# A change to a kernel

A Trainium2 kernel in Tile. Each change is traced through the code before it is run; then its result is given, and at the end why.

## The inputs

From the reference program:

~~~python
D_MODEL = 1024
BATCH = 1
SEQ = 1024
DEPTH = 1
CTX_LEN = 256
GRID_W = 64
MLA_HEADS = 8
NOPE_DIM = 64
ROPE_DIM = 32
V_DIM = 64
QK_DIM = NOPE_DIM + ROPE_DIM
Q_LORA = 256
KV_LORA = 128
MLA_WIDTH = MLA_HEADS * V_DIM
F_GROUPS = 4
F_GROUP_DIM = 128
F_WIDTH = F_GROUPS * F_GROUP_DIM
D_MIX = MLA_WIDTH + F_WIDTH
IN_SPLITS = (Q_LORA, KV_LORA, ROPE_DIM, MLA_WIDTH, F_WIDTH, F_WIDTH)
D_IN = sum(IN_SPLITS)
ROPE_BASE = 10000.0
Q_BLOCK = 128
LN_EPS = 1e-6
DEEPNORM_ALPHA = (2.0 * DEPTH) ** 0.25
DEEPNORM_BETA = (8.0 * DEPTH) ** -0.25
kernel_name = "hybrid_mla_fnet_prefix_block"
_drawn_inputs = setup_inputs
def setup_inputs(seed: int = 0) -> dict:
    key = jax.random.key(seed)
    ks = jax.random.split(key, 20)
    f32 = jnp.float32
    nrm = lambda k, shape, s: jax.random.normal(k, shape, f32) * s
    return {
        "x": nrm(ks[0], (BATCH, SEQ, D_MODEL), 1.0),
        "c": nrm(ks[1], (BATCH, D_MODEL), 1.0),
        "ctx": nrm(ks[2], (BATCH, CTX_LEN, D_MODEL), 1.0),
        "c_ctx": nrm(ks[3], (D_MODEL,), 1.0),
        "w_ada": nrm(ks[4], (DEPTH, D_MODEL, 3 * D_MODEL), 0.5 * D_MODEL ** -0.5),
        "b_ada": nrm(ks[5], (DEPTH, 3 * D_MODEL), 0.02),
        "w_in": nrm(ks[6], (DEPTH, D_MODEL, D_IN), D_MODEL ** -0.5),
        "b_in": nrm(ks[7], (DEPTH, D_IN), 0.02),
        "q_norm_g": 1.0 + nrm(ks[8], (DEPTH, Q_LORA), 0.02),
        "w_q_up": nrm(ks[9], (DEPTH, Q_LORA, MLA_HEADS * QK_DIM), Q_LORA ** -0.5),
        "kv_norm_g": 1.0 + nrm(ks[10], (DEPTH, KV_LORA), 0.02),
        "w_kv_up": nrm(ks[11], (DEPTH, KV_LORA, MLA_HEADS * (NOPE_DIM + V_DIM)), KV_LORA ** -0.5),
        "w_fourier": nrm(ks[12], (DEPTH, F_WIDTH, F_WIDTH), F_WIDTH ** -0.5),
        "b_fourier": nrm(ks[13], (DEPTH, F_WIDTH), 0.02),
        "w_out": nrm(ks[14], (DEPTH, D_MIX, D_MODEL), DEEPNORM_BETA * D_MIX ** -0.5),
        "b_out": nrm(ks[15], (DEPTH, D_MODEL), 0.02),
        "post_ln_g": 1.0 + nrm(ks[16], (DEPTH, D_MODEL), 0.02),
        "post_ln_b": nrm(ks[17], (DEPTH, D_MODEL), 0.02),
    }
def setup_inputs(seed=0):
    import zlib
    import numpy as np
    out = dict(_drawn_inputs(seed))
    spreads = {}
    factors = {'ctx': 8.0,
     'c_ctx': 8.0,
     'b_ada': 8.0,
     'b_in': 8.0,
     'q_norm_g': 8.0,
     'w_q_up': 8.0,
     'kv_norm_g': 8.0,
     'w_kv_up': 3.114,
     'b_fourier': 64.0,
     'b_out': 22.193,
     'post_ln_g': 7.963,
     'post_ln_b': 8.226}
    for name, (base, spread) in spreads.items():
        noise = np.random.default_rng([zlib.crc32(name.encode()), seed]).standard_normal(out[name].shape)
        drawn = base * np.exp(spread * noise) if base else spread * noise
        out[name] = __import__('jax').numpy.asarray(drawn.astype(out[name].dtype))
    for name, factor in factors.items():
        out[name] = (out[name] * factor).astype(out[name].dtype)
    return out
~~~

## The kernel

This version passes the check below. Parts that the changes do not touch are left out, as marked.

~~~python
import math
from contextlib import ExitStack
import numpy as np
import concourse.bass as bass
import concourse.tile as tile
from concourse import mybir
from concourse.masks import make_identity
from concourse._compat import with_exitstack
F32 = mybir.dt.float32
F32R = mybir.dt.float32r
F16 = mybir.dt.float16
I32 = mybir.dt.int32
AF = mybir.ActivationFunctionType
ALU = mybir.AluOpType
AX = mybir.AxisListType
ET = mybir.EngineType
PSUM = bass.MemoryType.PSUM
P = 128
D = 1024
T = 1024
TC = 256
HEADS = 8
QK = 96
EPS = 1e-6
ALPHA = 2.0 ** 0.25
SCALE = 1.0 / math.sqrt(QK)
# ... lines 27 to 34 stand in the diff
LO_CUTS = (((0, 1280, 'p'),), ((0, 1280, 'p'),))
# ... lines 36 to 50 stand in the diff
BP = False
BQ = {"0": False, "1": True, "v": "v"}['0']
BV = False
BACC = {'dynamic_dma_scratch_size': int('1024')}
LIFT = 15.0 * math.log(2.0)
@with_exitstack
def tile_hybrid_block(ctx: ExitStack, tc: tile.TileContext, a, out, dbg=None):
    nc = tc.nc
    const = ctx.enter_context(tc.tile_pool(name="const", bufs=1))
    big = ctx.enter_context(tc.tile_pool(name="big", bufs=NU4))
    small = ctx.enter_context(tc.tile_pool(name="small", bufs=2))
    def u4(shape, dt, name):
        return big.tile(shape, dt, tag="u4", name=name)
    def u5(shape, dt, name):
        return pools["e"].tile(shape, dt, tag="E", name=name, bufs=EB)
    pools = {}
    def tr(name):
        return pools["tr"].tile([P, 512], F32, tag="tr", name=name)
    def split(hi, lo, src, eng=None):
        nc.gpsimd.tensor_scalar(out=hi, in0=src, scalar1=1.0, scalar2=0.0, op0=ALU.mult, op1=ALU.add)
        (eng or nc.vector).tensor_tensor(out=lo, in0=src, in1=hi.bitcast(F32), op=ALU.subtract)
    rest = []
    def hi_v(hi, lo, src):
        nc.vector.tensor_scalar(out=hi, in0=src, scalar1=1.0, scalar2=0.0, op0=ALU.mult, op1=ALU.add)
        rest.append((hi, lo, src))
    def lo_v():
        hi, lo, src = rest.pop()
        nc.vector.tensor_tensor(out=lo, in0=src, in1=hi.bitcast(F32), op=ALU.subtract)
    def value(hi):
        return hi.bitcast(F32) if hi.dtype == F32R else hi
    def split_ps(hi, lo, ps, scale=None):
        if scale is None:
            nc.scalar.activation(out=hi, in_=ps, func=AF.Copy)
            nc.vector.tensor_tensor(out=lo, in0=ps, in1=value(hi), op=ALU.subtract)
        else:
            nc.scalar.activation(out=hi, in_=ps, func=AF.Copy, scale=scale)
            nc.vector.scalar_tensor_tensor(out=lo, in0=ps, scalar=scale, in1=value(hi),
                                           op0=ALU.mult, op1=ALU.subtract)
    def rsqrt(y, v, n):
        hv = small.tile([P, n], F32, tag="rs_v", name="rs_v")
        t = small.tile([P, n], F32, tag="rs_t", name="rs_t")
        nc.scalar.activation(out=t, in_=v, func=AF.Sqrt, bias=eps)
        nc.vector.tensor_scalar(out=hv, in0=v, scalar1=EPS, scalar2=-0.5, op0=ALU.add, op1=ALU.mult)
        nc.vector.reciprocal(out=y, in_=t)
        if n == 1:
            nc.vector.scalar_tensor_tensor(out=t, in0=y, scalar=hv, in1=y, op0=ALU.mult, op1=ALU.mult)
        else:
            nc.vector.tensor_tensor(out=t, in0=y, in1=y, op=ALU.mult)
            nc.vector.tensor_tensor(out=t, in0=t, in1=hv, op=ALU.mult)
        nc.vector.scalar_tensor_tensor(out=y, in0=t, scalar=1.5, in1=y, op0=ALU.add, op1=ALU.mult)
# ... lines 101 to 105 left out
    def dump(name, ap):
        if dbg is not None and name in dbg:
            nc.sync.dma_start(out=dbg[name], in_=ap)
    def mm3(ps, pairs, start=True):
        n = len(pairs)
        for i, (sh, sl, mh, ml) in enumerate(pairs):
            nc.tensor.matmul(ps, lhsT=sh, rhs=mh, start=(start and i == 0), stop=False)
            nc.tensor.matmul(ps, lhsT=sh, rhs=ml, start=False, stop=False)
            nc.tensor.matmul(ps, lhsT=sl, rhs=mh, start=False, stop=(i == n - 1))
# ... lines 115 to 121 left out
    ident = const.tile([P, P], F32, name="ident")
    make_identity(nc, ident)
    sel4 = const.tile([P, 4], F32, name="sel4")
    nc.vector.tensor_tensor(out=sel4[:, 0:2], in0=ident[:, 0:2], in1=ident[:, 32:34], op=ALU.add)
    nc.vector.tensor_tensor(out=sel4[:, 2:4], in0=ident[:, 64:66], in1=ident[:, 96:98], op=ALU.add)
    tr_ctx, ps_ctx, start_ctx = ExitStack(), ExitStack(), ExitStack()
    pools["tr"] = tr_ctx.enter_context(tc.tile_pool(name="ps_tr", bufs=3, space=PSUM, reuse_waits="tile"))
    pools["mm"] = ps_ctx.enter_context(tc.tile_pool(name="ps_mm", bufs=5, space=PSUM, reuse_waits="tile"))
    init = start_ctx.enter_context(tc.tile_pool(name="init", bufs=int("18"), reuse_waits="tile"))
    sc32 = init.tile([P, 8, 32], F32, tag="sc32", name="sc32", bufs=1)
    nc.vector.memset(sc32, 0.0)
    nc.scalar.activation(out=sc32[:, :, 0:2], in_=cc.rearrange("p (k t) -> p k t", t=2), func=AF.Silu)
    def i4(shape, name):
        return init.tile(shape, F32, tag="i4", name=name)
    def mm(name):
        return pools["mm"].tile([P, 512], F32, tag="mm", name=name)
    x_t = [None] * 8
    def load_x(t):
        x_t[t] = i4([P, D], f"x{t}")
        nc.sync.dma_start(out=x_t[t], in_=a["x"][t * P:(t + 1) * P, :])
    w_in = a["w_in"].rearrange("(k p) c -> p k c", p=P)
    class WBlock:
        def __init__(self, col, late=False):
            self.late, self.col, self.hi, self.lo, self.raw = late, col, [None] * 8, [None] * 8, [None] * 2
# ... lines 146 to 148 left out
        def load_half(self, kh):
            raw = i4([P, 4, 256], f"wr{self.col}_{kh}") if self.late else u4([P, 4, 256], F32, f"wr{self.col}_{kh}")
            nc.sync.dma_start(out=raw, in_=w_in[:, 4 * kh:4 * kh + 4, self.col:self.col + 256])
            self.raw[kh] = raw
        def split(self, kh, act=False, k0=0, k1=4):
            if k0 == 0:
                self.parts = (u4([P, 4, 256], F32R, f"wh{self.col}_{kh}"),
                              u4([P, 4, 256], F32R, f"wl{self.col}_{kh}"))
            hi, lo = self.parts
            (split_ps if act else split)(hi[:, k0:k1], lo[:, k0:k1], self.raw[kh][:, k0:k1])
            for k in range(k0, k1):
                self.hi[4 * kh + k] = hi[:, k, :]
                self.lo[4 * kh + k] = lo[:, k, :]
    class WPack:
        def __init__(self, col):
            self.col, self.raw = col, {}
            self.blocks = [WBlock(col + 256 * b) for b in range(3)]
        def load(self, kh, i):
            raw = self.raw[kh, i] = u4([P, 4, 256], F32, f"wr{kh}{i}")
            for k in range(4):
                b0, b1 = max(0, 4 * i - 3 * k), min(3, 4 * i + 4 - 3 * k)
                if b0 < b1:
                    p0 = 3 * k + b0 - 4 * i
                    nc.sync.dma_start(out=raw[:, p0:p0 + b1 - b0, :].rearrange("p b c -> p (b c)"),
                                      in_=w_in[:, 4 * kh + k, self.col + 256 * b0:self.col + 256 * b1])
        def split(self, kh, i, how=None, p0=0, p1=4):
            if p0 == 0:
                self.parts = (u4([P, 4, 256], F32R, f"wh{kh}{i}"), u4([P, 4, 256], F32R, f"wl{kh}{i}"))
            hi, lo = self.parts
            (how or split)(hi[:, p0:p1], lo[:, p0:p1], self.raw[kh, i][:, p0:p1])
            for p in range(p0, p1):
                k, b = divmod(4 * i + p, 3)
                self.blocks[b].hi[4 * kh + k] = hi[:, p, :]
                self.blocks[b].lo[4 * kh + k] = lo[:, p, :]
    mod = const.tile([P, 8, 4], F32, name="mod")
    w_mod = a["w_ada"].rearrange("(k p) (s c) -> p k s c", p=P, s=3)
    GROUPS = [(i,) for i in range(8)]
    ada, ada_ps, ada_rows = {}, {}, {}
    def load_group(g):
# ... lines 188 to 190 left out
        for k0 in range(0, 8, kk):
            w = i4([P, kk, 2, n], f"wada{g}_{k0}")
            for j in range(2):
                nc.sync.dma_start(out=w[:, :, j], in_=w_mod[:, k0:k0 + kk, j, c0:c0 + n])
            for i in range(kk):
                ada[g, k0 + i] = w[:, i]
    def ada_mms(g):
        n = P * len(GROUPS[g])
        ps = ada_ps[g] = tr(f"ada{g}")
# ... lines 200 to 204 left out
        row = small.tile([P, 256], F32, tag="h", name="row", bufs=4)
        nc.scalar.activation(out=row[:, 0:n], in_=ps[:, 0:n], func=AF.Copy)
        ada_rows[g] = row
    def ada_out(g):
        row, pt, m = ada_rows[g], ada_ps[g][:, 256:264], len(GROUPS[g])
        for i in range(m):
            nc.tensor.matmul(pt[:, 4 * i:4 * i + 4], lhsT=row[:, i * P:(i + 1) * P], rhs=sel4, start=True, stop=True)
        pv = pt[:, 0:4 * m].rearrange("p (i j) -> p i j", j=4)
        d0 = GROUPS[g][0]
        dts = slice(d0, d0 + m)
        nc.vector.tensor_tensor(out=mod[:, dts, 0:2], in0=pv[:, :, 0:2],
                                in1=bada[:, d0:d0 + m].unsqueeze(2).to_broadcast([P, m, 2]), op=ALU.add)
        nc.vector.scalar_tensor_tensor(out=mod[:, dts, 2:4], in0=pv[:, :, 2:4], scalar=1.0,
                                       in1=bada[:, 8 + d0:8 + d0 + m].unsqueeze(2).to_broadcast([P, m, 2]),
                                       op0=ALU.add, op1=ALU.add)
# ... lines 220 to 238 left out
    def modulate(tiles, dt, which, hi, lo):
        n = len(tiles) * P
        pt = tr(f"h{which}_{dt}")
# ... lines 242 to 252 left out
    def fm_mms(ps, w, m, half, ks, parts=range(3)):
        cs = slice(m * P, (m + 1) * P)
# ... lines 255 to 260 left out
    def x_tr(half, dt, ts=range(4)):
        if ts[0] == 0:
            xps[half, dt] = tr(f"x{half}_{dt}")
        pt = xps[half, dt]
        for t in ts:
            nc.tensor.transpose(pt[:, t * P:(t + 1) * P], x_t[4 * half + t][:, dt * P:(dt + 1) * P], ident)
    def x_out(half, dt):
        if (half, dt // 2) not in xnT:
            shape, name = [P, 2, 512], f"xnT{half}{dt // 2}"
# ... lines 270 to 291 left out
    def fin(half, dt, gs, parts=range(3)):
# ... lines 293 to 298 left out
    def fin_out(half, g):
        ps, hs, bias = fps[g, half], slice(512 * half, 512 * half + 512), bfm[:, 4 + g:5 + g]
# ... lines 301 to 436 left out
    def load_wt():
        for k2 in range(4):
            raw = i4([P, 2, 416], f"wtr{k2}")
            nc.sync.dma_start(out=raw, in_=w_in[:, 2 * k2:2 * k2 + 2, 0:416])
            wtr.append(raw)
    for b in range(1, 4):
# ... lines 443 to 450 left out
        else:
            for k2 in range(4):
                hi = u4([P, 2, 416], F32R, f"wth{k2}")
                lo = u4([P, 2, 416], F32R, f"wtl{k2}")
# ... lines 455 to 504 left out
    def normalise(t0, t1):
# ... lines 506 to 515 left out
        for t in range(t0, t1, 2):
            src, dst = psb[t // 2][:, :, 384:416], kr[:, t:t + 2, 64:96]
# ... lines 518 to 521 left out
    def latents_t(hf):
        cs = slice(512 * hf, 512 * hf + 512)
        for kt in range(2):
            pt = tr(f"qt{kt}{hf}")
# ... lines 526 to 528 left out
        pt = tr(f"ckt{hf}")
# ... lines 530 to 540 left out
    for kt in range(2):
        raw = u4([P, 768], F32, f"wqr{kt}")
        nc.sync.dma_start(out=raw, in_=a["w_q_up"][kt * P:(kt + 1) * P, :])
        hi = u4([P, 768], F32R, f"wqh{kt}")
        lo = u4([P, 768], F32R, f"wql{kt}")
# ... lines 546 to 585 left out
    def q_mms(t, hg):
        sl = slice(t * P, (t + 1) * P)
        ps = mm(f"qup{t}{hg}")
        cs = slice(384 * hg, 384 * hg + 384)
# ... lines 590 to 598 left out
    with tc.manual_schedule(engines={ET.PE}):
# ... lines 600 to 604 left out
        pt = tr("cktc")
# ... lines 606 to 610 left out
        pools["e"] = mid_ctx.enter_context(tc.tile_pool(name="epool", bufs=2, reuse_waits="tile"))
        qpool = mid_ctx.enter_context(tc.tile_pool(name="qpool", bufs=2, reuse_waits="tile"))
        q_sb = [qpool.tile([P, 4, 8, QK], F32, tag="q", name=f"q_sb{i}") for i in range(2)]
        def tables(nm, NK):
            tabs = []
            for ty in range(2):
                raw = u4([P, 4, NK], F32, f"{nm}r{ty}")
                nc.sync.dma_start(out=raw, in_=a[nm][ty])
                hi, lo = u4([P, 4, NK], F32R, f"{nm}h{ty}"), u4([P, 4, NK], F32R, f"{nm}l{ty}")
# ... lines 620 to 650 left out
    def evac(hi, lo, ps, pool, scale=None):
# ... lines 652 to 670 left out
    def build_kt(pair, c, pool):
        ms = slice(pair * P, (pair + 1) * P)
        n = 512 if c < 2 else 256
        pt = tr(f"kt{pair}{c}")
        src = ((ck_hi[:, 512 * c:512 * c + 512], ck_lo[:, 512 * c:512 * c + 512]) if c < 2
               else (ckc[:, 0, :], ckc[:, 1, :]))
        mm3(pt[:, 0:n], [(wk[:, 0, ms], wk[:, 1, ms], *src)])
        for e in range(2):
            s = (2 * pair + e) % NSET
            if c < 2:
                hi, lo = KTh[s][0:64, 512 * c:512 * c + 512], KTl[s][0:64, 512 * c:512 * c + 512]
            else:
                hi, lo = KTc[s][0:64, 0, :], KTc[s][0:64, 1, :]
            evac(hi, lo, pt[64 * e:64 * e + 64, 0:n], pool)
    V = {}
    def build_v(grp, i2, pool):
        if grp == 0 and i2 % 2 == 0:
            V[grp, i2 // 2] = u4([P, 2, 2, 4, 2, 64], F16, f"V{grp}{i2}")
        elif i2 == 0:
# ... lines 690 to 692 left out
        pt = tr(f"v{grp}{i2}")
        for i in range(2):
            mm3(pt[:, 256 * i:256 * i + 256],
# ... lines 696 to 698 left out
        evac(vt[:, :, 0, :], vt[:, :, 1, :], pt.rearrange("p (a c) -> p a c", c=64), pool)
    QTs = {}
    def build_qt(h, half, pool):
        pt = tr(f"qh{h}{half}")
        for i in range(4):
            nc.tensor.transpose(pt[0:QK, i * P:(i + 1) * P], q_sb[h // 4][:, h % 4, 4 * half + i, :], ident)
        QT = u4([P, 2, 512], F32R, f"QT{h}{half}")
        evac(QT[0:QK, 0, :], QT[0:QK, 1, :], pt[0:QK, :], pool, -SCALE)
        QTs[h, half] = QT
    NSET = 3
    KTh, KTl, KTc = [], [], []
    def key_rope():
        for s in range(NSET):
            KTh.append(u4([P, T], F32R, f"KTh{s}"))
            KTl.append(u4([P, T], F32R, f"KTl{s}"))
            if s == 0:
                c0 = u4([P, 2, 2, TC], F32R, "KTc0")
        KTc.extend([c0[:, 0], c0[:, 1], ckc_k1[:, 1]])
        for hf in range(3):
            n = 4 if hf < 2 else 2
            pt = tr(f"krt{hf}")
            for i in range(n):
                nc.tensor.transpose(pt[0:96, i * P:(i + 1) * P], kr[:, 4 * hf + i, :], ident)
            if hf < 2:
                cs = slice(512 * hf, 512 * hf + 512)
                split_ps(KTh[0][64:96, cs], KTl[0][64:96, cs], pt[64:96, :])
            else:
                split_ps(KTc[0][64:96, 0, :], KTc[0][64:96, 1, :], pt[64:96, 0:256])
    def key_rope_copy(s):
        for dst, src in ((KTh[s], KTh[0]), (KTl[s], KTl[0]), (KTc[s], KTc[0])):
            nc.sync.dma_start(out=dst[64:96].bitcast(F32), in_=src[64:96].bitcast(F32))
    mixf = gf
    pqs = []
    for par in range(2):
        pq = []
        for nt in range(4):
# ... lines 735 to 740 left out
            else:
                if nt % 2 == 0:
                    t2 = pools["e"].tile([P, 2, 2, 2, 4, 64], F32R, tag="ET", name=f"pqs{par}{nt}", bufs=ETB)
                t = t2[:, nt % 2]
            pv = ps.rearrange("p (g t c) -> p t g c", t=2, c=64)
            split_ps(t[:, :, 0], t[:, :, 1], pv)
# ... lines 747 to 749 left out
    nyq = pools["e"].tile([72, 2, 258], F32R, tag="EH", name="nyq", bufs=EHB)
    nc.gpsimd.memset(nyq.bitcast(F32), 0.0)
    wn = pools["e"].tile([72, 2, 512], F32R, tag="EH", name="wn", bufs=EHB)
    for rows, to in ((slice(0, 64), 0), (slice(64, 72), 1)):
        nc.gpsimd.tensor_scalar(out=wn[rows, to], in0=wnr[rows], scalar1=1.0, scalar2=0.0, op0=ALU.mult, op1=ALU.add)
    nc.vector.tensor_tensor(out=wn[64:72, 0], in0=wnr[64:72], in1=wn[64:72, 1].bitcast(F32), op=ALU.subtract)
# ... lines 756 to 761 left out
    for par, NK in enumerate((258, 256)):
# ... lines 763 to 766 left out
        if par == 1:
            tabs.append(tables("to", NK))
# ... lines 769 to 771 left out
        else:
            both = pools["e"].tile([P, 2, 2, 2, NK], F32R, tag="ET", name="ABT1", bufs=ETB)
            AT, BT = both[:, 0], both[:, 1]
        NT_ = nyq[:, par]
        for ty, dst in ((0, AT), (1, BT)):
            tab = tabs[par][ty]
            for gp in range(2):
                ps = mm(f"pd{par}{ty}{gp}")
                cs = slice(P * gp, P * gp + P)
                mm3(ps[:, 0:NK], [(pq[nt][:, ty, 0, cs], pq[nt][:, ty, 1, cs], *tab[nt]) for nt in range(4)])
                split_ps(dst[:, gp, 0, :], dst[:, gp, 1, :], ps[:, 0:NK])
            if ty == 0:
                ps = mm(f"pn{par}")
                for nt in range(4):
                    rows = pq[nt].rearrange("p t h c -> p (t h c)")[:, 512:1024:64]
                    for hl in range(2):
                        nc.tensor.matmul(ps[0:8, 0:NK], lhsT=rows, rhs=tab[nt][hl], start=(nt == 0 and hl == 0),
                                         stop=(nt == 3 and hl == 1))
                for r in (0, 64):
                    nc.scalar.activation(out=NT_[r:r + 8, 0:NK], in_=ps[0:8, 0:NK], func=AF.Copy)
                nc.vector.tensor_tensor(out=NT_[32:40, 0:NK], in0=ps[0:8, 0:NK], in1=value(NT_[0:8, 0:NK]), op=ALU.subtract)
        four.append((AT, BT, NT_))
        if par == 0:
            wsq = small.tile([P, 512], F32R, tag="h", name="wsq", bufs=4)
            nc.scalar.activation(out=wsq, in_=wkr[:, 1, :], func=AF.Square, scale=kg)
            ones = small.tile([P, P], F32R, tag="h", name="ones", bufs=4)
# ... lines 798 to 804 left out
            nc.vector.tensor_scalar(out=vp, in0=vp, scalar1=1e-18, scalar2=2.0 ** -10, op0=ALU.max, op1=ALU.mult)
            nc.vector.tensor_single_scalar(out=vp.bitcast(I32), in_=vp.bitcast(I32), scalar=0x7F800000, op=ALU.bitwise_and)
            nc.vector.reciprocal(out=vscale[:, 1], in_=vp)
        if par == 1:
            vrow = mm("vrow")
            dg = small.tile([P, 512], F32R, tag="h", name="dg", bufs=4)
            for b in range(4):
                nc.vector.tensor_scalar_mul(dg[:, b * P:(b + 1) * P], ident, vscale[:, 1, b:b + 1])
            nc.tensor.matmul(vrow, lhsT=ones, rhs=dg, start=True, stop=True)
            nc.vector.tensor_tensor(out=wkr[:, 1, :], in0=wkr[:, 1, :], in1=vrow, op=ALU.mult)
            split(wv[:, 0, :], wv[:, 1, :], wkr[:, 1, :])
    def fourier_out(par, m, alloc):
        AT, BT, NT_ = four[par]
        NK = (258, 256)[par]
        ms = slice(m * P, (m + 1) * P)
        pa, pb = alloc(f"pa{par}{m}"), alloc(f"pb{par}{m}")
        nc.tensor.matmul(pa[:, 0:NK], lhsT=wn[:, 0, ms], rhs=NT_[:, 0:NK], start=True, stop=False)
        mm3(pa[:, 0:NK], [(wp_hi[:, gp, ms], wp_lo[:, gp, ms], AT[:, gp, 0, :], AT[:, gp, 1, :])
                          for gp in range(2)], False)
        mm3(pb[:, 0:NK], [(wm_hi[:, gp, ms], wm_lo[:, gp, ms], BT[:, gp, 0, :], BT[:, gp, 1, :])
                          for gp in range(2)])
        ta = small.tile([P, 512], F32, tag="h", name="ta", bufs=4)
        nc.scalar.activation(out=ta[:, 0:NK], in_=pa[:, 0:NK], func=AF.Identity, bias=bfo[:, m:m + 1])
        mf = mixf[m]
        if par == 0:
            outs = ((slice(0, 513, 2), 0, 257, ALU.subtract), (slice(1022, 512, -2), 1, 256, ALU.add))
        else:
            outs = ((slice(1, 512, 2), 0, 256, ALU.subtract), (slice(1023, 512, -2), 0, 256, ALU.add))
        for ks, r0, r1, op in outs:
            tf = small.tile([P, 512], F32, tag="h", name="tf", bufs=4)
            nc.vector.tensor_tensor(out=tf[:, r0:r1], in0=ta[:, r0:r1], in1=pb[:, r0:r1], op=op)
            nc.gpsimd.tensor_tensor(out=mf[:, ks], in0=tf[:, r0:r1], in1=mf[:, ks], op=ALU.mult)
        return ta
    if KR == 0:
        first_keys()
    for par, NK in enumerate((258, 256)):
        for m in range(4 if par == 0 else 2):
            ta = fourier_out(par, m, mm)
# ... lines 843 to 851 stand in the diff
            self.grp, self.e = self.h // 4, self.h % 2
# ... lines 853 to 858 stand in the diff
            return QT[0:QK, 0, qs], QT[0:QK, 1, qs]
        def s_lat(self, j, c):
# ... lines 861 to 875 stand in the diff
                nc.scalar.activation(out=self.mx[:, j:j + 1], in_=self.mx[:, 2 + j:3 + j], func=AF.Identity, bias=lift)
            else:
                {"v": nc.vector, "p": nc.gpsimd}[BIA].tensor_scalar(out=self.mx[:, j:j + 1], in0=self.mx[:, 2 + j:3 + j], scalar1=LIFT, scalar2=0.0,
                                    op0=ALU.add, op1=ALU.add)
        def exp(self, j):
            qt = 2 * self.pr + j
            nc.scalar.activation(out=self.E[j], in_=self.E[j], func=AF.Exp, scale=-1.0, bias=self.mx[:, j:j + 1],
                                 accum_out=sums[self.h][:, qt:qt + 1])
        def hi(self, j):
            self.EH[j] = pools["e"].tile([P, 2, 1280], F16, tag="EH", name="EH", bufs=EHB)
            for c0, c1, eng in (HI_LAST if self.n >= NLAST else HI_CUTS)[j]:
                o, i = self.EH[j][:, 0, c0:c1], self.E[j][:, c0:c1]
                if eng == "a":
                    nc.scalar.activation(out=o, in_=i, func=AF.Copy)
                else:
                    {"v": nc.vector, "p": nc.gpsimd}[eng].tensor_scalar(out=o, in0=i, scalar1=1.0, scalar2=0.0,
                                                                        op0=ALU.mult, op1=ALU.add)
        def lo(self, j):
            for c0, c1, eng in (LO_LAST if self.n >= NLAST else LO_CUTS)[j]:
# ... lines 895 to 903 stand in the diff
            po = self.po[:, 0:256]
            tiles = self.ET.rearrange("p j t q -> p (j t) q")
# ... lines 906 to 912 stand in the diff
                    else:
                        g = kt % 2
                        nc.tensor.matmul(po[64 * g:64 * g + 64], lhsT=v[:, 0], rhs=e, start=False,
                                         stop=(kt >= 8), tile_position=(0, 64 * g))
        def pv_top(self):
            mine, other = self.rows()
            self.pvt = small.tile([P, 512], F32, tag="h", name="pvt", bufs=4)
            nc.scalar.activation(out=self.pvt[mine, 0:256], in_=self.po[other, 0:256], func=AF.Copy)
            if RP:
                nc.scalar.activation(out=self.pvt[mine, 256:512], in_=self.po[mine, 0:256], func=AF.Copy)
        def rows(self):
            e = self.e
            return slice(64 * e, 64 * e + 64), slice(64 - 64 * e, 128 - 64 * e)
        def pv_out(self):
            mine, other = self.rows()
            (nc.gpsimd if RP else nc.vector).tensor_tensor(
                out=ats[self.h // 2][mine, 256 * self.pr:256 * self.pr + 256],
                in0=self.pvt[mine, 256:512] if RP else self.po[mine, 0:256], in1=self.pvt[mine, 0:256], op=ALU.add)
    ats, sums, rinv, rbs = {}, {}, {}, {}
    def sum_rows(h):
        rinv[h] = small.tile([P, 8], F32, tag="ri", name="ri", bufs=3)
        nc.vector.reciprocal(out=rinv[h], in_=sums[h])
    def finish_rows(pair, half):
        rb = small.tile([P, 4, 2, 64], F32, tag="h", name="rb", bufs=4)
        for e in range(2):
            o, i = rb[:, :, e, :], rinv[2 * pair + e][:, 4 * half:4 * half + 4].unsqueeze(2).to_broadcast([P, 4, 64])
            if RBE == "a":
                nc.scalar.activation(out=o, in_=i, func=AF.Copy)
            else:
                nc.gpsimd.tensor_scalar(out=o, in0=i, scalar1=1.0, scalar2=0.0, op0=ALU.mult, op1=ALU.add)
        rbs[pair, half] = rb
    def finish_pair(pair, half):
        hs = slice(512 * half, 512 * half + 512)
        rb = rbs[pair, half]
        pt = tr(f"r{pair}{half}")
        for i in range(4):
            nc.tensor.transpose(pt[:, i * P:(i + 1) * P], rb[:, i].rearrange("p a b -> p (a b)"), ident)
        def out():
            nc.vector.scalar_tensor_tensor(out=gm[pair][:, hs], in0=pt, scalar=vscale[:, 0, pair:pair + 1],
                                           in1=gm[pair][:, hs], op0=ALU.mult, op1=ALU.mult)
            {'v': nc.vector, 'p': nc.gpsimd}[GME].tensor_tensor(out=gm[pair][:, hs], in0=ats[pair][:, hs], in1=gm[pair][:, hs], op=ALU.mult)
        on_dve(out)
    ORDER = [4, 5, 6, 7, 0, 1, 2, 3]
    wo, mix, gate = {}, {}, []
    def gate_rows():
        g = u4([P, D], F32, "gate")
# ... lines 959 to 977 stand in the diff
        kt = ORDER[i]
        mh, ml = mix[kt][0][:, sl], mix[kt][1][:, sl]
        wh, wl = wo[kt]
        for st, w in ((mh, wh), (mh, wl), (ml, wh)):
            for c in cuts:
                nc.tensor.matmul(ps[c], lhsT=st, rhs=w[:, c[0]:c[1]], start=(i == 0 and st is mh and w is wh),
# ... lines 984 to 993 stand in the diff
    for h in range(HEADS - 1):
        if h % 2:
            for c in range(3):
                fills[4 * h + FT['k'][c]].append(lambda c=c, p=(h + 1) // 2: build_kt(p, c, BP))
        for hf in range(2):
            fills[4 * h + FT['q'][hf]].append(lambda hf=hf, h1=h + 1: build_qt(h1, hf, BQ))
        if h % 2:
            p = h // 2
            fills[4 * h + FT['r']].append(lambda p=p: (finish_rows(p, 0), finish_rows(p, 1)))
            for hf in range(2):
                fills[4 * h + FT['p'][hf]].append(lambda hf=hf, p=p: finish_pair(p, hf))
    for i, n in enumerate(FT['v']):
        fills[n].append(lambda i=i: build_v(1, i, BV))
    fills[FT['g']].append(gate_rows)
    pairs = {n: Pair(n) for n in range(NP)}
    def start_head(h):
        if h % 2 == 0:
# ... lines 1011 to 1018 stand in the diff
    warm = small.tile([P, 1], F32, tag="warm", name="warm")
    nc.scalar.activation(out=warm, in_=ta[:, 0:1], func=AF.Exp, scale=0.0)
    p0 = pairs[0]
    with tc.manual_schedule(engines={ET.PE}):
        VA, VB = eval('(1,3)')
        for i2 in range(VA):
            build_v(0, i2, False)
        p0.s_lat(0, 0)
        p0.s_lat(0, 1)
        p0.s_lat(0, 2)
        for i2 in range(VA, VB):
            build_v(0, i2, False)
        p0.max_lat(0)
        p0.bias(0)
        p0.exp(0)
        if "h0'" not in SEQ:
            p0.hi(0)
        if "l0'" not in SEQ:
            p0.lo(0)
        p0.s_lat(1, 0)
        p0.s_lat(1, 1)
        p0.s_lat(1, 2)
        for i2 in range(VB, 3):
            build_v(0, i2, False)
        p0.max_lat(1)
        p0.bias(1)
        p0.exp(1)
        if "h1'" not in SEQ:
            p0.hi(1)
        if "l1'" not in SEQ:
            p0.lo(1)
        for m in range(2, 4):
            fourier_out(1, m, tr)
    for m in range(4):
        dump(f"mixf{m}", mixf[m])
    with tc.manual_schedule(engines={{'P': ET.PE, 'V': ET.DVE, 'A': ET.Activation, 'G': ET.Pool, 'S': ET.SP}[c] for c in MAN}):
        for n in range(NP + LAG):
            nxt, prv = pairs.get(n + 1), pairs.get(n - LAG)
# ... lines 1057 to 1069 stand in the diff
                if op[-1] == "'":
# ... lines 1071 to 1077 stand in the diff
                        if len(op) == 2 or op[2] == "abc"[hf]:
                            who.s_lat(k, hf)
                elif c == "m":
                    who.max_lat(k)
                elif c == "t":
                    who.bias(k)
                elif c == "x":
                    who.exp(k)
                elif op == "ga" or op == "gv":
                    for ab in ("a" if op == "ga" else "av"):
# ... lines 1088 to 1093 stand in the diff
                    who.lo(k)
                elif c == "P":
                    lst = PVL[int(op[1])]
                    who.pv(lst, first=lst[0] == 0, last=lst[-1] == 9)
                elif c == "R":
                    who.pv_out() if op == "Rv" else who.pv_top()
                elif c == "f":
                    if fill:
                        late["on"] = n > 0
                        fill.pop(0)()
                        late["on"] = False
                elif c == "s":
# ... lines 1106 to 1114 stand in the diff
            while fill:
                fill.pop(0)()
            for ab in "av":
# ... lines 1118 to 1124 stand in the diff
                sum_rows(HEADS - 1)
                for hf in range(2):
                    finish_rows(HEADS // 2 - 1, hf)
                    finish_pair(HEADS // 2 - 1, hf)
    for m in range(4):
        dump(f"mixa{m}", gm[m])
    mid_ctx.close()
    tail = ctx.enter_context(tc.tile_pool(name="tail", bufs=8, reuse_waits="tile"))
    def tl(name):
# ... lines 1134 to 1141 stand in the diff
    nc.gpsimd.tensor_tensor(out=bo, in0=bo, in1=gate[0], op=ALU.mult)
    lng = tl("lng")
    nc.sync.dma_start(out=lng, in_=a["post_ln_g"].to_broadcast([P, D]))
    lnb = tl("lnb")
    nc.sync.dma_start(out=lnb, in_=a["post_ln_b"].to_broadcast([P, D]))
    def finish(t, ps):
        sl = slice(t * P, (t + 1) * P)
        xr = tl(f"xr{t}")
        nc.sync.dma_start(out=xr, in_=a["x"][sl, :])
        nc.vector.scalar_tensor_tensor(out=xr, in0=xr, scalar=ALPHA, in1=bo, op0=ALU.mult, op1=ALU.add)
        st = small.tile([P, 3, 6], F32, tag="bnf", name="bnf")
        for j, c in enumerate(ps):
            cs = slice(*c)
            nc.vector.tensor_tensor(out=xr[:, cs], in0=ps[c], in1=xr[:, cs], op=ALU.add)
            nc.vector.bn_stats(out=st[:, j, :], in_=xr[:, cs])
        mv = small.tile([P, 2], F32, tag="mvf", name="mvf")
        nc.vector.bn_aggr(out=mv, in_=st[:, 0:len(ps), :])
        rs = small.tile([P, 1], F32, tag="rsf", name="rsf")
        if t == 7:
            nm = small.tile([P, 1], F32, tag="nmf", name="nmf")
            nc.vector.tensor_scalar(out=nm, in0=mv[:, 0:1], scalar1=-1.0, scalar2=0.0, op0=ALU.mult, op1=ALU.add)
        rsqrt(rs, mv[:, 1:2], 1)
        for c in ps:
            cs = slice(*c)
            if t == 7 and c[0] >= 512:
                nc.scalar.activation(out=xr[:, cs], in_=xr[:, cs], func=AF.Identity, bias=nm)
                nc.gpsimd.tensor_tensor(out=xr[:, cs], in0=xr[:, cs], in1=lng[:, cs], op=ALU.mult)
                continue
            nc.vector.scalar_tensor_tensor(out=xr[:, cs], in0=xr[:, cs], scalar=mv[:, 0:1], in1=lng[:, cs],
                                           op0=ALU.subtract, op1=ALU.mult)
        for c in ps:
            cs = slice(*c)
            nc.vector.scalar_tensor_tensor(out=xr[:, cs], in0=xr[:, cs], scalar=rs, in1=lnb[:, cs],
                                           op0=ALU.mult, op1=ALU.add)
            nc.sync.dma_start(out=out[sl, cs], in_=xr[:, cs])
    for t in range(3):
        if t not in pss:
# ... lines 1179 to 1185 stand in the diff
    for t in range(3, 7):
        ps = po_t(t)
        for i in range(8):
# ... lines 1189 to 1195 stand in the diff
    finish(7, ps)
    at_ctx.close()
def _constants():
    n = np.arange(512, dtype=np.float64)
    s = 1.0 / math.sqrt(1024 * 128)
    c = np.arange(128)[:, None]
    j = np.arange(64)[None, :]
    ct = np.cos(2 * np.pi * ((c * j) % 128) / 128) * s
    ct[:, 0] *= 0.5
    st = np.sin(2 * np.pi * ((c * j) % 128) / 128) * s
    st[:, 0] = np.where(np.arange(128) % 2 == 0, 1.0, -1.0) * s
    dft = np.concatenate([ct, st], 1).astype(np.float32)
    def tab(k):
        ang = 2 * np.pi * ((n[:, None] * k[None, :]) % 1024) / 1024
        t = np.stack([np.cos(ang), np.sin(ang)])
        return np.ascontiguousarray(t.reshape(2, 4, 128, -1).transpose(0, 2, 1, 3)).astype(np.float32)
    to = tab(2.0 * np.arange(256) + 1)
# ... lines 1213 to 1217 left out
    cs = np.cos(ang.astype(np.float64))
    sn = np.sin(ang.astype(np.float64))
    lay = lambda t: np.ascontiguousarray(t.reshape(8, 128, 32).transpose(1, 0, 2)).astype(np.float32)
    return {"dft": dft, "to": to, "te": te, "rcos": lay(np.concatenate([cs, cs], 1)),
            "rsin": lay(np.concatenate([-sn, sn], 1))}
def _layout(inputs):
# ... lines 1224 to 1228 left out
    d = {
        "x": i["x"][0], "ctx": i["ctx"][0],
        "cols": np.concatenate([
            np.stack([i["c"][0].reshape(8, 128).T, i["c_ctx"].reshape(8, 128).T], 2).reshape(128, 16),
            i["b_ada"][0, 0:2048].reshape(16, 128).T, b_in[416:1952].reshape(12, 128).T,
            i["q_norm_g"][0].reshape(2, 128).T, i["kv_norm_g"][0].reshape(128, 1),
            i["b_fourier"][0].reshape(4, 128).T], 1),
# ... lines 1236 to 1240 left out
        "w_out": i["w_out"][0], "b_out": i["b_out"], "post_ln_g": i["post_ln_g"], "post_ln_b": i["post_ln_b"],
# ... lines 1242 to 1244 left out
def kernel(**inputs):
# ... lines 1246 to 1250 left out
    for name, v in arrays.items():
        feed[f"in_{name}_dram"] = v
        aps[name] = nc.dram_tensor(f"in_{name}_dram", v.shape, mybir.dt.from_np(v.dtype), kind="ExternalInput").ap()
# ... lines 1254 to 1258 left out
~~~

## The check

Each version is built for the chip and then run in the instruction-level simulator with its race detector on. The run must end, and the outputs must be finite and agree with the reference within bounds. A version can fail by a data race, a semaphore race, a deadlock, NaN or inf, wrong values, a read of memory that it has not written, or a refusal by the build. The simulator fills memory that was never written with NaN and refuses most reads of bytes that still belong to an earlier tile. Tile gives a tile its slot at its first write; tiles of one tag take their slots in the order in which the code first writes them, while other ready work may be reordered; a deadlock over slots is found when the kernel is built. The race detector takes semaphore waits and drains, with what follows from them, as order. Queue order serves between TensorE's matmuls and transposes, except in the row-tile case below; on another engine it does not order a compute instruction's write after an earlier compute instruction's read, whatever the distance. It also counts as data races, when nothing orders them, two engines on one PSUM bank and 32-partition quadrant, reads included; two matmuls from different row tiles of one tiling mode into one bank and quadrant; and two Pool instructions in which different Q7 cores both read or both write the same 16 partitions, the cores being counted from each operand's start partition. A wait on an engine's compute instruction covers its earlier compute instructions. Most reads of SBUF or PSUM bytes last written under another tensor's name are refused, padding included.

## Change 1, to the kernel above

~~~diff
--- before.py
+++ after.py
@@ -27,8 +27,10 @@
 NU4 = int('30')
 PVT = '1' == '1'
 RP = '0' == '1'
-MAN = 'P'
-SEQ = "ga S0 h1' l1' f P0 P1 ga Ra Rv m0 t0 s x0 s h0 l0 S1b S1c E0 E3 gv S1a m1 t1 f gv E2 x1 E1".split()
+MAN = 'PVAGS'
+ON_PE = set()
+KCUT = ((0, 1, 2, 3), (4, 5, 6, 7), (8, 9))
+SEQ = "gv S0a S0c S0b x1' f m0 ga h1' P0 S1b P1 S1a S1c t0 x0 Ra gv m1 f l1' t1 Rv h0 l0 ga s s".split()
 PVL = eval('[[0,1,2,3,4],[5,6,7,8,9]]')
 TABP = eval('(("to", 0),)')
 HI_CUTS = (((0, 1280, 'a'),), ((0, 1280, 'a'),))
@@ -36,15 +38,15 @@
 RBE = 'p'
 GME = 'p'
 BIA = 'v'
-SEQ2 = "S0c S0a h1' E1 l1' P0 S0b S1c P1 ga Ra Rv m0 t0 x0 h0 s s l0 ga S1b E0 E3 f gv S1a m1 t1 f gv E2 x1".split() or SEQ
+SEQ2 = "gv S0a S0c S0b x1' f m0 ga h1' E P0 S1b P1 E E S1a S1c t0 x0 Ra gv m1 f l1' t1 s Rv h0 l0 ga s s s".split()
 NSEQ2 = int('30')
 NLAST = int('28')
 HI_LAST = HI_CUTS
 LO_LAST = LO_CUTS
-LATE = eval('(30, 31, 32, 33)')
+INSIDE = (((4, 18, 20), (5, 22, 23), (6, 26, 26), (7, 28, 29)), ((0, 30, 31), (1, 31, 32)))
 NHI = int('8')
 EB = int('3')
-FT = eval("{'k': [0, 0, 1], 'q': [1, 2], 'r': 4, 'p': [5, 5], 'v': [14, 14, 15, 15, 15], 'g': 22, 's': [24, 27]}")
+FT = eval("{'k': [0, 0, 1], 'q': [1, 2], 'r': 4, 'p': [5, 5], 'v': [11, 14, 15, 16, 17], 'g': 18}")
 ETB = int('3')
 LAG = int('2')
 EHB = int('3')
@@ -843,9 +845,9 @@
     ps_ctx.close()
     tr_ctx.close()
     at_ctx = ExitStack()
-    pools["tr"] = at_ctx.enter_context(tc.tile_pool(name="ps_tr2", bufs=2, space=PSUM, reuse_waits="tile"))
+    pools["tr"] = at_ctx.enter_context(tc.tile_pool(name="ps_tr2", bufs=3, space=PSUM, reuse_waits="tile"))
     ps_s = at_ctx.enter_context(tc.tile_pool(name="ps_s", bufs=1, space=PSUM, reuse_waits="tile"))
-    SS = [ps_s.tile([P, 1536], F32, tag=f"SS{j}", name=f"SS{j}") for j in range(2)]
+    SA = ps_s.tile([P, 2560], F32, tag="SS", name="SS")
     class Pair:
         def __init__(self, n):
             self.n, self.h, self.pr = n, n // 4, n % 4
@@ -853,6 +855,7 @@
             self.E, self.EH, self.ET = [None, None], [None, None], None
             self.mx = None
             self.po = None
+            self.pt = {}
         def q(self, j):
             QT = QTs[self.h, self.pr // 2]
             qs = slice(((2 * self.pr + j) % 4) * P, ((2 * self.pr + j) % 4) * P + P)
@@ -861,15 +864,15 @@
             s = self.h % NSET
             if c < 2:
                 cs = slice(512 * c, 512 * c + 512)
-                k, o = (KTh[s][0:QK, cs], KTl[s][0:QK, cs]), 512 * c
+                k, o = (KTh[s][0:QK, cs], KTl[s][0:QK, cs]), 1536 * j + 512 * c
             else:
-                k, o = (KTc[s][0:QK, 0, :], KTc[s][0:QK, 1, :]), 1024
-            mm3(SS[j][:, o:o + k[0].shape[-1]], [(*self.q(j), *k)])
+                k, o = (KTc[s][0:QK, 0, :], KTc[s][0:QK, 1, :]), 1024 + 256 * j
+            mm3(SA[:, o:o + k[0].shape[-1]], [(*self.q(j), *k)])
         def max_lat(self, j):
             if j == 0:
                 self.mx = small.tile([P, 4], F32, tag="mx", name="mx")
             self.E[j] = u5([P, 1280], F32, "E")
-            nc.vector.tensor_scalar(out=self.E[j], in0=SS[j][:, 0:1280], scalar1=0.0, scalar2=3e38,
+            nc.vector.tensor_scalar(out=self.E[j], in0=SA[:, 1280 * j:1280 * j + 1280], scalar1=0.0, scalar2=3e38,
                                     op0=ALU.add, op1=ALU.min, accum_out=self.mx[:, 2 + j:3 + j])
         def bias(self, j):
             if BIA == "a":
@@ -895,9 +898,27 @@
                 cs = slice(c0, c1)
                 {"v": nc.vector, "p": nc.gpsimd}[eng].tensor_tensor(
                     out=self.EH[j][:, 1, cs], in0=self.E[j][:, cs], in1=self.EH[j][:, 0, cs], op=ALU.subtract)
-            if j == 0:
+            self.weights_t()
+            nc.sync.dma_start(out=self.ET[:, j], in_=self.EH[j].rearrange("p l k -> p (l k)"), transpose=True)
+        def weights_t(self):
+            if self.ET is None:
                 self.ET = pools["e"].tile([P, 2, 20, P], F16, tag="ET", name="ET", bufs=ETB)
-            nc.sync.dma_start(out=self.ET[:, j], in_=self.EH[j].rearrange("p l k -> p (l k)"), transpose=True)
+        def on_pe(self, j):
+            return (self.n, j) in ON_PE
+        def e_tr(self, j, c):
+            self.weights_t()
+            kts = KCUT[c]
+            pt = self.pt[j, c] = tr("et")
+            for i, kt in enumerate(kts):
+                nc.tensor.transpose(pt[:, i * P:(i + 1) * P], self.E[j][:, kt * P:(kt + 1) * P], ident)
+        def e_out(self, j, c, what="av"):
+            k0, n = KCUT[c][0], len(KCUT[c])
+            pt = self.pt[j, c][:, 0:n * P].rearrange("p (k q) -> p k q", q=P)
+            hi, lo = self.ET[:, j, k0:k0 + n], self.ET[:, j, 10 + k0:10 + k0 + n]
+            if "a" in what:
+                nc.scalar.activation(out=hi, in_=pt, func=AF.Copy)
+            if "v" in what:
+                nc.vector.tensor_tensor(out=lo, in0=pt, in1=hi, op=ALU.subtract)
         def pv(self, kts, first=False, last=False):
             if first:
                 self.po = tr("pv")
@@ -906,7 +927,7 @@
             for hl in range(2):
                 for kt in kts:
                     v = V[self.grp, kt // 4][:, kt // 2 % 2, kt % 2, self.h % 4]
-                    t, d = 10 * hl + kt, 20
+                    t, d = 10 * hl + kt, 20 + (kt + 2) % 10 - kt
                     e = tiles[:, t:t + d + 1:d, :]
                     if hl == 0:
                         nc.tensor.matmul(po, lhsT=v.rearrange("p l c -> p (l c)"), rhs=e, start=(kt == 0), stop=False)
@@ -959,19 +980,24 @@
         for j in range(2):
             nc.sync.dma_start(out=g[:, 512 * j:512 * j + 512], in_=gsum[j:j + 1, :].to_broadcast([P, 512]))
         gate.append(g)
-    def prep(kt, alloc=None, n=1, parts=None):
-        raw = alloc(f"wor{kt}") if alloc else u4([P, D], F32, f"wor{kt}")
-        nc.sync.dma_start(out=raw, in_=a["w_out"][kt * P:(kt + 1) * P, :])
-        part = parts or (lambda name: u4([P, D], F32R, name))
-        wo[kt] = (part(f"woh{kt}"), part(f"wol{kt}"))
-        mix[kt] = (part(f"mh{kt}"), part(f"ml{kt}"))
+    raws = {}
+    def load_wo(kt, alloc=None):
+        raws[kt] = alloc(f"wor{kt}") if alloc else u4([P, D], F32, f"wor{kt}")
+        nc.sync.dma_start(out=raws[kt], in_=a["w_out"][kt * P:(kt + 1) * P, :])
+    def prep(kt, n=2, part=None, how=None):
+        part = part or (lambda name: u4([P, D], F32R, name))
+        how = how or split
         src = mixf[kt - 4] if kt >= 4 else gm[kt]
         cs = [slice(D // n * i, D // n * (i + 1)) for i in range(n)]
         def gated(c):
-            nc.vector.tensor_tensor(out=raw[:, c], in0=raw[:, c], in1=gate[0][:, c], op=ALU.mult)
+            nc.vector.tensor_tensor(out=raws[kt][:, c], in0=raws[kt][:, c], in1=gate[0][:, c], op=ALU.mult)
+        def parts(to, name, c, x):
+            if kt not in to:
+                to[kt] = (part(f"{name}h{kt}"), part(f"{name}l{kt}"))
+            how(to[kt][0][:, c], to[kt][1][:, c], x[:, c])
         return ([lambda c=c: gated(c) for c in cs]
-                + [lambda c=c: split(wo[kt][0][:, c], wo[kt][1][:, c], raw[:, c]) for c in cs]
-                + [lambda c=c: split(mix[kt][0][:, c], mix[kt][1][:, c], src[:, c]) for c in cs])
+                + [lambda c=c: parts(wo, "wo", c, raws[kt]) for c in cs]
+                + [lambda c=c: parts(mix, "m", c, src) for c in cs])
     HALVES = ((0, 512), (512, 1024))
     def out_mms(ps, t, i, cuts=HALVES):
         sl = slice(t * P, (t + 1) * P)
@@ -984,10 +1010,11 @@
                                  stop=(i == 7 and st is ml))
     def po_t(t):
         if t % 4 < 2:
-            return {c: SS[t % 4][:, c[0]:c[1]] for c in HALVES}
+            o = 1536 * (t % 4)
+            return {c: SA[:, o + c[0]:o + c[1]] for c in HALVES}
         if t % 4 == 2:
             return {c: tr(f"o{t}{c[0]}") for c in HALVES}
-        return {c: SS[c[0] // 512][:, 1024:1536] for c in HALVES}
+        return {HALVES[0]: SA[:, 1024:1536], HALVES[1]: tr(f"o{t}")}
     NP = 4 * HEADS
     fills = {n: [] for n in range(NP + LAG)}
     fills[0] = [lambda: build_qt(0, 1, False)] + [lambda i2=i2: build_v(0, i2, False) for i2 in range(3, 5)]
@@ -1011,8 +1038,8 @@
             ats[h // 2] = u4([P, T], F32, f"at{h}")
         sums[h] = small.tile([P, 8], F32, tag="sums", name="sums")
     steps, pss = [], {}
-    early = {(0, 0): (0, 0), (0, 1): (0, 1), (1, 0): (1, 0), (1, 1): (1, 1)}
-    done = {}
+    early = [(t, i) for i in range(len(INSIDE[0])) for t in range(2)]
+    done = set()
     start_head(0)
     key_rope_copy(1)
     key_rope_copy(2)
@@ -1057,13 +1084,13 @@
             h = n // 4
             if nxt is not None and (n + 1) % 4 == 0:
                 start_head((n + 1) // 4)
-            if n % 4 == 3 and n < NP - 1:
-                sum_rows(n // 4)
             fill = fills[n]
-            if n in FT['s']:
-                steps += prep(4 + FT['s'].index(n), n=2)
-            if n in LATE:
-                steps += prep(ORDER[2 + LATE.index(n)])
+            for kt, r, _ in INSIDE[0] + INSIDE[1]:
+                if n == r:
+                    load_wo(kt)
+            for kt, _, r in INSIDE[0] + INSIDE[1]:
+                if n == r:
+                    steps += prep(kt, how=split_ps if n >= NP - 2 else None)
             for op in (SEQ2 if n >= NSEQ2 else SEQ):
                 k = int(op[1]) if len(op) > 1 and op[1].isdigit() else 0
                 who, c = nxt, op[0]
@@ -1071,7 +1098,9 @@
                     who = pairs.get(n)
                 if c in "PR":
                     who = prv
-                if c in "SCmtxhlPR" and who is None:
+                if c in "SCmtxhlPRTU" and who is None:
+                    continue
+                if c in "hlTU" and who.on_pe(k) != (c in "TU"):
                     continue
                 if c == "S":
                     for hf in range(3):
@@ -1088,6 +1117,10 @@
                         for f in late[ab]:
                             f()
                         late[ab].clear()
+                elif c == "T":
+                    who.e_tr(k, "abc".index(op[2]))
+                elif c == "U":
+                    who.e_out(k, "abc".index(op[2]))
                 elif c == "h":
                     who.hi(k)
                 elif c == "l":
@@ -1106,9 +1139,9 @@
                     if steps:
                         steps.pop(0)()
                 elif c == "E":
-                    if (n - NP + 1, k) in early:
-                        done[n] = done.get(n, -1) + 1
-                        t, i = early[n - NP + 1, done[n]]
+                    if n >= NP - 1 and early:
+                        t, i = early.pop(0)
+                        done.add((t, i))
                         if t not in pss:
                             pss[t] = po_t(t)
                         out_mms(pss[t], t, i)
@@ -1118,7 +1151,9 @@
                 for f in late[ab]:
                     f()
                 late[ab].clear()
-            if n == NP - 1 or n == NP + LAG - 1:
+            if n % 4 == 3 and n < NP - 1:
+                sum_rows(n // 4)
+            if n == NP + LAG - 1:
                 while steps:
                     steps.pop(0)()
             if n == NP + LAG - 1:
@@ -1134,8 +1169,9 @@
         return tail.tile([P, D], F32, tag="tl", name=name)
     def tw(name):
         return tail.tile([P, D], F32R, tag="tw", name=name)
-    for kt in ORDER[2 + len(LATE):]:
-        for step in prep(kt, tl, parts=tw if kt in ORDER[-2:] else None):
+    for kt in ORDER[sum(map(len, INSIDE)):]:
+        load_wo(kt, tl)
+        for step in prep(kt, 1, tw, split_ps):
             step()
     bo = tl("bo")
     nc.sync.dma_start(out=bo, in_=a["b_out"].to_broadcast([P, D]))
@@ -1179,7 +1215,7 @@
             pss[t] = po_t(t)
     for i in range(8):
         for t in range(3):
-            if (t, i) not in early.values():
+            if (t, i) not in done:
                 out_mms(pss[t], t, i)
     for t in range(3):
         finish(t, pss[t])
@@ -1189,7 +1225,7 @@
             out_mms(ps, t, i)
         finish(t, ps)
     ps = dict(zip(((0, 512), (512, 768), (768, 1024)),
-                  (tr("o70"), SS[1][:, 1024:1280], SS[0][:, 0:256])))
+                  (tr("o70"), SA[:, 1024:1280], SA[:, 0:256])))
     for c in ps:
         for i in range(8):
             out_mms(ps, 7, i, (c,))
~~~

### Trace

1. Hunks in order.
 - Constants: `MAN = 'PVAGS'` puts five engines under manual order; new `SEQ`, `SEQ2`, `INSIDE`, `FT`; `ON_PE` is empty.
 - PSUM: pool `ps_tr2` goes from 2 to 3 slots; `SS[0]`, `SS[1]` (1536 columns each) become one `SA` of 2560.
 - `Pair`: `self.pt`; `s_lat` offsets; `max_lat` source; `weights_t`, `on_pe`, `e_tr`, `e_out`; the `pv` stride `d`.
 - `load_wo` and `prep` are split; `po_t` is remapped.
 - `early` becomes a list and `done` a set; the loop gains T/U and loads by `INSIDE`; `sum_rows` moves to the trip's end.
 - Tail: preps through `tw`, the `done` filter, and the pieces of t=7.

2. PSUM space. 2560 × 4 = 10240 B is 5 banks exactly; with 3 `tr` banks that makes 8. `tr_ctx` and `ps_ctx` are closed first. It fits.

3. Does any matmul cross a bank? For j=0, c=0,1,2 give 0:512, 512:1024 and 1024:1280. For j=1, c=0 gives 1536:2048, c=1 gives 2048:2560, and c=2 gives 1024+256=1280:1536. No output crosses one. Bank 2 holds both context pieces. The start of j=1's piece clears only written-bits, as the Trainium skill on PSUM states, and j=0's group has already ended there, so its data stay. DVE's m0 reads bank 2 and S1c writes it; m0 is emitted before S1c, m1 before the next S0c, and both accesses are on one tensor, whose same-bank pairs Tile orders across engines.

4. Key order. `max_lat(1)` reads 1280:2560, so E[1] holds context keys in tiles 0,1 and latent keys in tiles 2..9. In `pv`, `d = 20 + (kt + 2) % 10 - kt`. For kt=0, hl=0, t=0 and d=22 pick tiles 0 and 22: j=1's tile 2, latent 0. For kt=7, hl=1, t=17 and d=22 pick 17 and 39, with stop 40. For kt=8, hl=0, d=12 picks 8 and 20, context in both. For kt=9, hl=1 the pair is 19 and 31. Each slice has two entries inside 40. The permutation agrees with the stride.

5. Slots under manual order. E has 3: E[n+1][0] in m0 takes the slot of E[n-1][1], last read by `l1'` one trip earlier; E[n+1][1] in m1 takes that of E[n][0], last read by l0 one trip earlier. ET has 3: `l0` of trip n makes ET[n+1] after P0 and P1 have read ET[n-2]. EH: `h1'` at n=0 follows nyq, whose last use in `fourier_out(1, 3)` is emitted in the prologue. Each release is emitted before the write that needs it.

6. `tr` slots. A trip holds a first-fill tile, `pv`, and a second-fill tile. The first fill's deferred work is flushed by `ga` and by `gv` before the second `f`; `Rv` frees `pv`. Three slots suffice. `on_dve` is in left-out lines; nothing printed makes a cycle.

7. Fill timing. V group 1 is built at trips 11, 14, 15, 16, 17. Its first reader is pair 16, whose PV runs at n=18, after the end-of-trip `while fill`. `gate_rows` runs at 18; the first gated step runs at 20. Both are in time.

8. Prep steps. kt=4 gives 6 steps at n=20, popped two per trip (20, 21, 22). kt=5 takes 23..25, kt=6 takes 26..28. kt=7 starts at 29 and ends in 30, where SEQ2 has four `s`. `early` is (0,0),(1,0),(0,1),... , eight entries with i up to 3, kt up to 7. The E ops begin at n=31, when no S op runs since `nxt` is None, and SA's last scores were read by m1 at n=30. kt=0 and 1 read gm[0] and gm[1], finished by n=17. Nothing is read before it is made.

9. `sum_rows(n // 4)` at the end of trip 4h+3. The column for the head's last tile is now written by `x1'` in that same trip, so the move is needed and holds. `finish_rows` for p=0 runs at n=8, after rinv[1] at the end of n=7. The last head is summed at 33.

10. `x1'` at the first trip. Old SEQ had `x1`, acting on `nxt`. New SEQ has `x1'`, and `if op[-1] == "'":` sets `who = pairs.get(n)`. At n=0 that is pair 0, and it runs `who.exp(1)`. Is pair 0's exp(1) skipped in the prologue, as hi and lo are? The prologue guards those with `if "h1'" not in SEQ:` and `if "l1'" not in SEQ:`, but `p0.exp(1)` stands bare after `p0.bias(1)`, and no hunk touches it. Nothing between refills E[1] of pair 0: m0 at n=0 allocates for pair 1. So exp is applied twice, in place, to head 0's query tile 1.

11. Could the second exp be harmless? It computes `AF.Exp, scale=-1.0, bias=self.mx[:, j:j + 1]` on E that is already exponentiated, and rewrites `sums[0][:, 1:2]`. QT carries -SCALE, so mx = −(max score) + 10.4. Sizes: q has norm gain 8 and weights ×8, about 64 per element; the no-rope keys have 8 × 3.114, about 25. Over 64 dimensions a dot product spreads about 8·64·25 = 12800, times 0.102 about 1300. The maximum over 1280 keys is thus in the thousands, and mx about −4000.

12. After the first exp each element is 0 up to 2^15. The second gives exp(−E − 4000 or so), which is 0 in fp32 for every key. The accumulated sum is 0 in every such row. `sum_rows(0)` at n=3 executes `nc.vector.reciprocal(out=rinv[h], in_=sums[h])`, hence inf. `finish_rows` copies it, and the PE transpose and the product with a zero PV row lead to inf·0 = NaN in gm[0], then in the output. For other trips, `x1'` is the only exp(1) of pair n, since `x1` is gone, so only this tile is hit.

13. Remaining places. `po_t`: t=0 uses banks 0,1; t=1 banks 3,4; t=2 two `tr`; t=3 bank 2 plus one `tr`. t=7 uses `tr`, SA[1024:1280] and SA[0:256], in separate banks, after t=4's and t=3's reads. The tail preps kt=2,3 with n=1: raws from `tl`, four `tw` tiles of 8. T and U never fire, as no such op is in either sequence. The u4 demand over 30 slots depends on left-out lines and cannot be totalled.

14. Weighing. The stride, banks and slots close. The doubled exp at n=0 is certain on every schedule, since it is ordinary ordered work with no race in it. It underflows to a zero sum, so a non-finite value is forecast at the reciprocal; plain wrong values would follow only if the maxima were small, which the input factors exclude. A deadlock over unseen u4 slots is the lesser chance.

Verdict before the run: it produces NaN or inf (chance of passing: 4 in 100).

### Result

The version produced NaN or inf.

~~~text
NonfiniteError: ri_3043 has 8192 nonfinite elements, 25%
~~~

## Trying a fix

Steps 10 to 12 found it. `ri_3043` is the reciprocal tile. `finish_rows` reads four of its columns broadcast to `[P, 4, 64]`, 32768 elements; one bad column is 8192, or 25%. Step 12's single zero-sum column fits. The prologue must leave `exp(1)` to `x1'`.

~~~diff
--- before.py
+++ after.py
@@ -1070,5 +1070,6 @@
         p0.max_lat(1)
         p0.bias(1)
-        p0.exp(1)
+        if "x1'" not in SEQ:
+            p0.exp(1)
         if "h1'" not in SEQ:
             p0.hi(1)
~~~

With the guard, pair 0's second tile gets its only exponential at trip 0, after `bias(1)` and before `h1'`, so its sum stays positive. No tile or slot is added, and `sum_rows(0)` still comes later. The run stopped early, so faults in the later trips or the tail could still be hidden: `split_ps` preps, early output matmuls and the `po_t` banks. Recounting those shows the printed order holding, so a pass is likely. Chance of passing: 83 in 100.

The patched version passed the check.

The run bears out the cause and the patched version passes; it was not run on a chip. The guard cures the fault: one of the two exponentials goes, no wait is written in its place, and the check is the same. It gives up none of the change, though pair 0's `exp(1)` now runs in trip 0 instead of the prologue. The primed ops in `SEQ` are `x1'`, `h1'` and `l1'`, all now guarded, so no other place needs mending.

## Why change 1 failed

The rule comes from the code: an op primed in `SEQ` acts on the current pair, so the prologue must skip it for pair 0. Before the change `x1` acted on `nxt`, and pair 0 got its exp from the prologue alone. The fault would show on a chip too, since the doubled exp and the zero sum are plain program arithmetic.

The trace in hindsight. Step 10 decided it, and steps 11 and 12 carried it to the zero sum and the reciprocal. One step is false: step 13 says "four `tw` tiles of 8", but `prep` calls `part` four times for each of kt=2 and kt=3, so eight of the eight slots are used, which still fits. Step 6 is incomplete: trips 0, 9, 17 and 25 hold more than two fills, and `while fill` runs the rest after the sequence. The slot accounts in steps 5 and 6 and the open `u4` demand of step 13 rest partly on left-out lines. The patched version passed, so those doubts are settled for the build and simulator. The NaN in `gm[0]` of step 12 was not reached, as the check stopped at `ri`. No second fault showed.

To carry over. When a schedule string moves an op from the next item to the current one, check that the prologue no longer performs that op for the first item.
